# A change to a kernel

A Trainium2 kernel in Tile. Each change is traced through the code before it is run; then its result is given, and at the end why.

## The inputs

From the reference program:

~~~python
D_MODEL = 1024
BATCH = 1
SEQ = 256
DEPTH = 2
GRID_W = 64
CTX_LEN = 256
ATT_HEADS = 8
ATT_HEAD_DIM = 64
ATT_QK_DIM = ATT_HEADS * 2 * ATT_HEAD_DIM
ATT_V_DIM = ATT_HEADS * 2 * ATT_HEAD_DIM
Q_BLOCK = 128
ROPE_BASE = 10000.0
ROPE_PAIRS = ATT_HEAD_DIM // 4
SSD_D_INNER = 2 * D_MODEL
SSD_HEAD_DIM = 64
SSD_HEADS = SSD_D_INNER // SSD_HEAD_DIM
SSD_GROUPS = 8
SSD_STATE = 128
SSD_CONV = 5
SSD_CHUNK = 128
SSD_CONV_DIM = SSD_D_INNER + 2 * SSD_GROUPS * SSD_STATE
D_FF = 4 * D_MODEL
N_BRANCH = 2
N_MOD = 6
IN_DIM = 2 * ATT_QK_DIM + ATT_V_DIM + SSD_D_INNER + SSD_CONV_DIM + 2 * SSD_HEADS + N_BRANCH * D_MODEL
kernel_name = 'hybrid_diffattn_ssd_dit_trunk'
~~~

The reference program's inputs, by name, type and shape:

~~~text
x: float32 [1, 256, 1024]
c: float32 [1, 1024]
ctx: float32 [1, 256, 1024]
c_ctx: float32 [1024]
ada_w: float32 [2, 1024, 6144]
ada_b: float32 [2, 6144]
norm_mix_g: float32 [2, 1024]
w_in: float32 [2, 1024, 11328]
conv_w: float32 [2, 5, 4096]
conv_b: float32 [2, 4096]
dt_bias_f: float32 [2, 32]
dt_bias_b: float32 [2, 32]
a_log_f: float32 [2, 32]
a_log_b: float32 [2, 32]
ssd_d: float32 [2, 32]
ssd_norm_g: float32 [2, 2048]
lambda_q1: float32 [2, 64]
lambda_k1: float32 [2, 64]
lambda_q2: float32 [2, 64]
lambda_k2: float32 [2, 64]
attn_subln_g: float32 [2, 128]
w_attn_o: float32 [2, 1024, 1024]
w_ssd_o: float32 [2, 2048, 1024]
w_out: float32 [2, 1024, 1024]
norm_mlp_g: float32 [2, 1024]
w_mlp1: float32 [2, 1024, 4096]
w_mlp2: float32 [2, 4096, 1024]
final_norm_g: float32 [1024]
~~~

## The kernel

This version passes the check below. Parts that the changes do not touch are left out, as marked.

~~~python
import math
from contextlib import ExitStack
import numpy as np
import concourse.bass as bass
import concourse.tile as tile
from concourse import mybir
from concourse._compat import with_exitstack
F32 = mybir.dt.float32
F32R = mybir.dt.float32r
BF16 = mybir.dt.bfloat16
I32 = mybir.dt.int32
AF = mybir.ActivationFunctionType
ALU = mybir.AluOpType
AX = mybir.AxisListType
PSUM = bass.MemoryType.PSUM
DRAM = bass.MemoryType.DRAM
P = 128
D = 1024
KD = D // P
SEQ = 256
TOK = 512
NT = 4
DEPTH = 2
G = 8
HPG = 4
HD = 64
KF = 4
NV = 8 + 8 + 16 + 160 + 32 + 16 + 1 + 48
VB = 272
@with_exitstack
def trunk(ctx, tc, x_in, c_in, ada_w, wt, wb, pv, rows, consts, fin_g, out):
    nc = tc.nc
    V, A, PE, GP = nc.vector, nc.scalar, nc.tensor, nc.gpsimd
    pool = lambda name, bufs=1, **kw: ctx.enter_context(tc.tile_pool(name=name, bufs=bufs, **kw))
    cp = pool("cp")
    wp = pool("wp")
    hp = pool("hp")
# ... lines 38 to 49 stand in the diff
    def S_tile(i, n=TOK):
        return sp.tile([P, n], F32, tag=f"S{i}", name=f"S{i}")
    def raw_tile(src, n):
        raw = wp.tile([P, n], F32, tag="raw", name="raw", bufs=4)
        nc.sync.dma_start(raw, src)
        return raw
    def load_w(src, n=D, eng=None):
        raw = raw_tile(src, n)
        hi = wp.tile([P, n], F32R, tag="whi", name="whi", bufs=3)
        A.copy(hi, raw)
        lo = wp.tile([P, n], F32R, tag="wlo", name="wlo", bufs=2)
        (eng or GP).tensor_sub(lo, raw, hi.bitcast(F32))
        return hi, lo
    def mm3(ps, w, xs, n, first=True, last=True):
        hi, lo = w
        nk = len(xs)
        for k, (xh, xl) in enumerate(xs):
            ks = slice(k * P, (k + 1) * P)
            PE.matmul(ps, lhsT=hi[:, ks], rhs=xh[:, :n], start=first and k == 0, stop=False)
            PE.matmul(ps, lhsT=hi[:, ks], rhs=xl[:, :n], start=False, stop=False)
            PE.matmul(ps, lhsT=lo[:, ks], rhs=xh[:, :n], start=False, stop=last and k == nk - 1)
    def rsqrt_small(pl, y, x, shp):
        t = pl.tile(shp, F32, tag="nwt", name="nwt", bufs=2)
        V.tensor_scalar(t.bitcast(I32), x.bitcast(I32), 1, None, op0=ALU.logical_shift_right)
        V.tensor_scalar(y.bitcast(I32), t.bitcast(I32), -1.0, float(0x5F3759DF), op0=ALU.mult, op1=ALU.add)
        V.tensor_scalar(x, x, -0.5, None, op0=ALU.mult)
        for _ in range(3):
# ... lines 77 to 117 stand in the diff
    def make_h(pl, xs, rb, aff, bof, T):
        hs = []
        for k in range(KD):
            t = pl.tile([P, T], F32, tag="ht", name="ht", bufs=3)
            V.tensor_mul(t, xs[k][:, :T], rb)
            V.tensor_scalar(t[:, 0:SEQ], t[:, 0:SEQ], aff[:, k, 0:1], bof[:, k, 0:1], op0=ALU.mult, op1=ALU.add)
            if T > SEQ:
                A.activation(t[:, SEQ:T], t[:, SEQ:T], AF.Identity, scale=aff[:, k, 1:2], bias=bof[:, k, 1:2])
            hi = hp.tile([P, TOK], F32R, tag=f"hh{k}", name=f"hh{k}")
            A.copy(hi[:, :T], t)
            lo = hp.tile([P, TOK], F32R, tag=f"hl{k}", name=f"hl{k}")
# ... lines 129 to 155 stand in the diff
        nc.sync.dma_start(t, pv[l])
# ... lines 157 to 166 stand in the diff
        T = TOK if full else SEQ
        ntq = T // P
        chunks = (2, 3, 0, 1) if full else (0, 1)
# ... lines 170 to 175 left out
        lay = ExitStack()
        lp = lay.enter_context(tc.tile_pool(name=f"lp{l}", bufs=1))
        pvl = pvs[l]
        nmg, nlg, sng = pvl[:, 0:8], pvl[:, 8:16], pvl[:, 16:32]
        cw, cb, dch, subg = pvl[:, 32:192], pvl[:, 192:224], pvl[:, 224:240], pvl[:, 240:241]
        modc = modcs[l]
        ada_bias(l, 0, 16, 2)
# ... lines 183 to 189 stand in the diff
            x_spill = []
            for k in range(KD):
                d = dp.tile([P, T], F32, tag=f"xd{k}", name=f"xd{k}")
                nc.sync.dma_start(d, xs[k][:, :T])
                x_spill.append(d)
        ph = ExitStack()
        wk = ph.enter_context(tc.tile_pool(name=f"wk{l}", bufs=1))
        def tmp(tag="th", bufs=3, n=TOK):
            return wk.tile([P, n], F32, tag=tag, name=tag, bufs=bufs)
# ... lines 199 to 204 left out
        V.tensor_reduce(lams, lamp, axis=AX.X, op=ALU.add)
        A.activation(lams, lams, AF.Exp)
        neglam = wk.tile([P, 1], F32, name="neglam")
        V.scalar_tensor_tensor(out=neglam, in0=lams[:, 1:2], scalar=-lam_init, in1=lams[:, 0:1],
                               op0=ALU.add, op1=ALU.subtract)
        subs = wk.tile([P, 1], F32, name="subs")
        V.tensor_scalar(subs, subg, 1.0 - lam_init, None, op0=ALU.mult)
        u = tmp()[:, :NT * 64].rearrange("p (t h) -> p t h", t=NT)
        vt = [[None, None] for _ in range(NT)]
        KP = ((0, 3), (3, 6), (6, 8))
        for j in range(4):
            psv = []
            for t in range(NT):
# ... lines 218 to 224 stand in the diff
                hi, lo = load_w(wb[l, :, o:o + (b - a) * VB], n=(b - a) * VB)
                for t in range(NT):
                    for k in range(a, b):
                        xh, xl = hs[k]
                        r = slice((k - a) * VB, (k - a + 1) * VB)
                        ts_ = slice(t * P, (t + 1) * P)
                        ps = psv[t]
                        PE.matmul(ps[:, :VB], lhsT=xh[:, ts_], rhs=hi[:, r], start=k == 0, stop=False)
# ... lines 233 to 251 left out
        V.scalar_tensor_tensor(out=e, in0=u, scalar=-1.0, in1=u, op0=ALU.mult, op1=ALU.max)
        A.activation(e, e, AF.Exp, scale=-1.0)
        V.tensor_scalar(s2, e, 2.0, None, op0=ALU.add)
# ... lines 255 to 258 left out
        for q in (13, 11, 9, 7, 5, 3, 1):
            V.tensor_mul(dt, dt, s2)
            V.tensor_scalar(dt, dt, 1.0 / q, None, op0=ALU.add)
        V.tensor_scalar(u, u, 0.0, None, op0=ALU.max)
        V.tensor_scalar(e, e, 2.0, None, op0=ALU.mult)
        V.tensor_mul(dt, dt, e)
        V.tensor_add(dt, dt, u)
        ea = wk.tile([P, 64], F32, name="ea")
        A.activation(ea, rowt[:, 64:128], AF.Exp)
# ... lines 268 to 277 stand in the diff
        for dst, mf, mb in ((ecs, Um, Lm), (wst, SLm, SUm), (cdec, ones, ones)):
            ps = pm.tile([P, NT, 64], F32, tag="m", name="ps_cs")
# ... lines 280 to 285 stand in the diff
        V.tensor_scalar(dt4, dt, 0.25, None, op0=ALU.mult)
        dch5 = wk.tile([P, 16], F32, name="dch5")
# ... lines 288 to 294 stand in the diff
            ps = pp.tile([P, TOK], F32, tag="pp", name=name)
            mm3(ps[:, :n], w, hs, n)
            return ps
        def conv_silu(ps, wi, n, tag, bufs):
            ns = n // SEQ
            a = wk.tile([P, TOK], F32, tag=tag, name=tag, bufs=bufs)
            A.activation(a[:, :n], ps[:, :n], AF.Identity, scale=cw[:, wi * 5 + 2:wi * 5 + 3], bias=cb[:, wi:wi + 1])
            av = a[:, :n].rearrange("p (s t) -> p s t", s=ns)
            pv_ = ps[:, :n].rearrange("p (s t) -> p s t", s=ns)
            for j in (0, 1, 3, 4):
                sh = j - 2
                d0, d1 = max(0, -sh), SEQ - max(0, sh)
                V.scalar_tensor_tensor(out=av[:, :, d0:d1], in0=pv_[:, :, d0 + sh:d1 + sh],
                                       scalar=cw[:, wi * 5 + j:wi * 5 + j + 1], in1=av[:, :, d0:d1],
                                       op0=ALU.mult, op1=ALU.add)
            t = tmp()
# ... lines 311 to 317 stand in the diff
            osb = wk.tile([P, 4, P], F32, tag="osb", name="osb", bufs=1)
            tq = list(range(ntq))
            ets = {}
            ats = {}
            def span(t):
                return (0, TOK) if t < 2 else (SEQ, SEQ)
            def scores(t):
                koff, nk = span(t)
# ... lines 326 to 334 stand in the diff
                    A.activation(ex[:, :nk], ps[:, :nk], AF.Exp, scale=0.125, bias=mx[:, c:c + 1],
                                 accum_out=s0a[:, t:t + 1] if c == 0 else mx[:, 2:3])
                    es.append(ex)
                V.reciprocal(mx[:, 3:4], mx[:, 2:3])
                V.scalar_tensor_tensor(out=mx[:, 3:4], in0=mx[:, 3:4], scalar=s0a[:, t:t + 1], in1=neglam,
                                       op0=ALU.mult, op1=ALU.mult)
                V.scalar_tensor_tensor(out=es[0][:, :nk], in0=es[1][:, :nk], scalar=mx[:, 3:4], in1=es[0][:, :nk],
                                       op0=ALU.mult, op1=ALU.add)
                ets[t] = es[0]
            def atr(t):
                koff, nk = span(t)
                pt = pm.tile([P, TOK], F32, tag="m", name="ps_at")
                for kt in range(nk // P):
                    PE.transpose(pt[:, kt * P:(kt + 1) * P], ets[t][:, kt * P:(kt + 1) * P], ident)
                aT = tmp("aT", 2)
                A.copy(aT[:, :nk], pt[:, :nk])
                ats[t] = aT
            def pvm(t):
                koff, nk = span(t)
                po = pm.tile([P, P], F32, tag="m", name="ps_o")
                for kt in range(nk // P):
                    PE.matmul(po, lhsT=ats[t][:, kt * P:(kt + 1) * P], rhs=vt[kt + koff // P][half][:, hc:hc + P],
                              start=kt == 0, stop=kt == nk // P - 1)
                A.activation(osb[:, t, :], po, AF.Square, accum_out=ssa[:, t:t + 1])
                A.copy(osb[:, t, :], po)
            def onorm():
                n = slice(0, ntq)
                y = wk.tile([P, 4], F32, tag="ya", name="ya", bufs=2)
                V.scalar_tensor_tensor(out=s0a[:, n], in0=s0a[:, n], scalar=1e-6, in1=s0a[:, n], op0=ALU.mult, op1=ALU.mult)
                V.scalar_tensor_tensor(out=s0a[:, n], in0=ssa[:, n], scalar=1.0 / P, in1=s0a[:, n], op0=ALU.mult, op1=ALU.add)
                rsqrt_small(wk, y[:, n], s0a[:, n], [P, ntq])
                for t in tq:
                    A.activation(osb[:, t, :], osb[:, t, :], AF.Copy, scale=y[:, t:t + 1])
            def oT():
                pt = pm.tile([P, TOK], F32, tag="m", name="ps_oT")
                for t in tq:
                    PE.transpose(pt[:, t * P:(t + 1) * P], osb[:, t, :], ident)
                if g % 2 == 0:
                    att_d.append(dp.tile([P, 2, T], F32, tag=f"att{g // 2}", name=f"att{g // 2}"))
                ao = tmp("yz", 2)
                A.activation(ao[:, :T], pt[:, :T], AF.Copy, scale=subs)
                nc.sync.dma_start(att_d[g // 2][:, g % 2, :], ao[:, :T])
            xtok = wk.tile([P, NT, 2 * P], F32, tag="xtok", name="xtok")
            btok = wk.tile([P, NT, P], F32, tag="btok", name="btok")
# ... lines 379 to 385 stand in the diff
                    for t in range(NT):
                        PE.transpose(pt[:, t, :], x2[i][:, t * P:(t + 1) * P], ident)
                    A.mul(xtok[:, :, i * P:(i + 1) * P], pt, 0.5)
                pt = pm.tile([P, NT, P], F32, tag="m", name="ps_bt")
                for t in range(NT):
# ... lines 391 to 397 stand in the diff
            def state(t, d, nxt):
                ps = pm.tile([P, HPG, HD], F32, tag="m", name="ps_st")
# ... lines 400 to 420 stand in the diff
                PE.matmul(pcb, lhsT=b2[:, tk], rhs=c2[:, tk], start=True, stop=True)
                cbu = wk.tile([P, P], F32, tag="cbu", name="cbu", bufs=2)
                V.tensor_mul(cbu, pcb, Um)
                cbl = wk.tile([P, P], F32, tag="cbl", name="cbl", bufs=2)
                V.tensor_mul(cbl, pcb, Lm)
                M = wk.tile([P, HPG, P], F32, tag="M", name="M", bufs=2)
                for h in range(HPG):
                    A.activation(M[:, h, :], cbu, AF.Copy, scale=dt4[:, t, 4 * g + h:4 * g + h + 1])
                    V.scalar_tensor_tensor(out=M[:, h, :], in0=cbl, scalar=dt4[:, t, 32 + 4 * g + h:33 + 4 * g + h],
                                           in1=M[:, h, :], op0=ALU.mult, op1=ALU.add)
# ... lines 431 to 457 stand in the diff
                    pt = pm.tile([P, TOK], F32, tag="m", name="ps_yT")
# ... lines 459 to 467 stand in the diff
                    else:
                        sq = tmp()
                        A.activation(sq[:, :T], yz[:, :T], AF.Square)
                        V.tensor_add(ssacc, ssacc, sq[:, :T])
                yz_d.append(yd)
            if full:
                toks(); scores(0); xdec(2, 0); xdec(3, 1); rbuild(2); yield
                cbm(2); state(2, 0, 3); state(3, 1, 2); scores(1); xdec(3, 0); xdec(2, 1); yield
                seg(2); rbuild(3); atr(0); state(3, 0, 0); state(2, 1, 1); cbm(3); scores(2); xdec(0, 0); xdec(1, 1); yield
                seg(3); rbuild(0); pvm(0); atr(1); state(0, 0, 1); state(1, 1, 0); ych(2); scores(3); yield
# ... lines 478 to 495 stand in the diff
                if next(gen, 0) == 0:
                    live.remove(gen)
        def rope(raw, qk):
            sw = tmp("sw", 1).rearrange("p (a n) -> p a n", a=2)
            for b in range(4):
                nc.sync.dma_start(sw[b * 32:(b + 1) * 32], raw[(b ^ 1) * 32:(b ^ 1) * 32 + 32])
# ... lines 502 to 507 stand in the diff
                step()
                x2.append(conv_silu(proj(TOK), 2 * g + i, TOK, f"x2{i}", 2))
            step()
            b2 = conv_silu(proj(TOK), 16 + g, TOK, "b2", 2)
            step()
            c2 = conv_silu(proj(T), 24 + g, T, "c2", 2)
            raw = tmp("rw", 1).rearrange("p (a n) -> p a n", a=2)
            qk = wk.tile([P, 2, TOK], F32, tag="qk", name="qk", bufs=1)
            for i in range(2):
                step()
                n = T if i == 0 else TOK
                ps = proj(n)
# ... lines 520 to 537 stand in the diff
            ps = proj(T)
            t = S_tile(f, T)
            A.activation(t, ps[:, :T], AF.Tanh, scale=0.5)
# ... lines 541 to 548 stand in the diff
        def pair_split(r, dst, scale):
            for i in range(2):
                rv = r[:, i * T:(i + 1) * T]
                if scale is not None:
                    V.tensor_scalar(rv, rv, scale[:, i:i + 1], None, op0=ALU.mult)
                hi, lo = dst(i)
                A.copy(hi, rv)
                (V if i == 0 else GP).tensor_sub(lo, rv, hi.bitcast(F32))
                yield hi, lo
        def h_pair(k):
            hi = hp.tile([P, TOK], F32R, tag=f"hh{k}", name=f"hh{k}")
            lo = hp.tile([P, TOK], F32R, tag=f"hl{k}", name=f"hl{k}")
            return hi[:, :T], lo[:, :T]
        def y_pair(k):
            hi = yp.tile([P, T], F32R, name=f"yh{k}")
            lo = yp.tile([P, T], F32R, name=f"yl{k}")
            return hi, lo
        tgs, att, yzs = [], [], []
        for f in range(KD):
            ps = proj(T)
# ... lines 569 to 574 stand in the diff
        for f in range(KD):
            w = next_w()
            pa = pp.tile([P, TOK], F32, tag="pp", name="ps_ao")
            mm3(pa[:, :T], w, att, T)
# ... lines 579 to 585 stand in the diff
        for f in range(KD):
            t = tgs[f]
            V.scalar_tensor_tensor(out=t, in0=t, scalar=1.0, in1=rbs_sb, op0=ALU.add, op1=ALU.mult)
            pa = pp.tile([P, TOK], F32, tag="pp", name="ps_so")
# ... lines 590 to 601 stand in the diff
        V.tensor_scalar(mod2h, modc[:, 16:24, 0:ns], 0.5, None, op0=ALU.mult)
        aff2 = lp.tile([P, KD, ns], F32, name="aff2")
# ... lines 604 to 609 stand in the diff
            nc.sync.dma_start(xt, x_spill[f])
            w = next_w()
            ps = pp.tile([P, TOK], F32, tag="pp", name="ps_out")
            mm3(ps[:, :T], w, mg, T)
            for s, a, b in segs:
# ... lines 615 to 625 stand in the diff
            cnt[0] += 1
            return V if not full and cnt[0] % 3 == 0 else GP
        for q in range(KF):
            rs = []
            for j in range(8):
                ps = proj(T, alt())
                r = mp.tile([P, T], F32, tag="r", name="r", bufs=3)
                V.tensor_scalar(r, ps[:, :T], 0.0, None, op0=ALU.max)
                V.tensor_mul(r, r, ps[:, :T])
                hi = mp.tile([P, TOK], F32R, tag=f"rh{j}", name=f"rh{j}", bufs=2)
                lo = mp.tile([P, TOK], F32R, tag=f"rl{j}", name=f"rl{j}", bufs=2)
# ... lines 637 to 644 stand in the diff
                w = next_w(alt())
                ps = pp.tile([P, TOK], F32, tag="pp", name="ps_m2")
                mm3(ps[:, :T], w, rs, T)
                for s, a, b in segs:
# ... lines 649 to 658 stand in the diff
                nc.sync.dma_start(out[:, f, :], xs[f])
        lay.close()
def _tiles(w):
    kt, n = w.shape[0] // P, w.shape[1] // P
    return w.reshape(kt, P, n, P).transpose(2, 1, 0, 3)
def _layout(inp):
    f = lambda a: np.ascontiguousarray(np.asarray(a))
    inp = {k: np.asarray(v) for k, v in inp.items()}
# ... lines 667 to 673 left out
    for l in range(DEPTH):
# ... lines 675 to 680 left out
        so = _tiles(inp["w_ssd_o"][l]).reshape(8, P, 2, 8, P).transpose(0, 2, 1, 3, 4)
        wo = _tiles(inp["w_out"][l])
        m1 = _tiles(inp["w_mlp1"][l])
# ... lines 684 to 690 stand in the diff
        t += list(wo)
        for i in range(KF):
            t += list(m1[8 * i:8 * i + 8]) + list(m2[i])
        wts.append(np.stack(t).reshape(len(t), P, D))
        dv = np.concatenate([wi[:, 9216:9280], wi[:, 2048:3072]], 1)
        wbs.append(dv.reshape(KD, P, 4, VB).transpose(1, 2, 0, 3).reshape(P, 4 * KD * VB))
# ... lines 697 to 703 left out
        rws.append(np.broadcast_to(rw, (P, 384)))
    arr["wt"], arr["wb"], arr["pv"], arr["rows"] = f(np.stack(wts)), f(np.stack(wbs)), f(np.stack(pvs)), f(np.stack(rws))
    i = np.arange(P)
    r, cidx = i[:, None], i[None, :]
    masks = [r == cidx, r <= cidx, r >= cidx, r > cidx, r < cidx, r >= 0 * cidx]
    tok = np.arange(SEQ)
    inv = np.float32(10000.0) ** (-np.arange(16, dtype=np.float32) / 16)
# ... lines 711 to 717 stand in the diff
def kernel(**inputs):
    import concourse.bacc as bacc
    from concourse.bass_utils import run_bass_kernel_spmd
# ... lines 721 to 723 left out
    out = nc.dram_tensor("out", (P, KD, SEQ), F32, kind="ExternalOutput").ap()
# ... lines 725 to 729 left out
~~~

## The check

Each version is built for the chip and then run in the instruction-level simulator with its race detector on. The run must end, and the outputs must be finite and agree with the reference within bounds. A version can fail by a data race, a semaphore race, a deadlock, NaN or inf, wrong values, a read of memory that it has not written, or a refusal by the build. The simulator fills memory that was never written with NaN and refuses most reads of bytes that still belong to an earlier tile. Tile gives a tile its slot at its first write; tiles of one tag take their slots in the order in which the code first writes them, while other ready work may be reordered; a deadlock over slots is found when the kernel is built. The race detector takes semaphore waits and drains, with what follows from them, as order. Queue order serves between TensorE's matmuls and transposes, except in the row-tile case below; on another engine it does not order a compute instruction's write after an earlier compute instruction's read, whatever the distance. It also counts as data races, when nothing orders them, two engines on one PSUM bank and 32-partition quadrant, reads included; two matmuls from different row tiles of one tiling mode into one bank and quadrant; and two Pool instructions in which different Q7 cores both read or both write the same 16 partitions, the cores being counted from each operand's start partition. A wait on an engine's compute instruction covers its earlier compute instructions. Most reads of SBUF or PSUM bytes last written under another tensor's name are refused, padding included.

## Change 1, to the kernel above

~~~diff
--- before.py
+++ after.py
@@ -38,12 +38,10 @@
     sp = pool("sp")
     dp = pool("dp", space=DRAM)
     pp = pool("pp", bufs=3, space=PSUM)
-    psc = pool("psc", bufs=2, space=PSUM)
-    pm = pool("pm", bufs=3, space=PSUM)
+    pm = pool("pm", bufs=5, space=PSUM)
     onecol = cp.tile([P, 1], F32, name="onecol")
     V.memset(onecol, 1.0)
-    cact = cp.tile([P, 2, D], F32, name="cact")
-    nc.sync.dma_start(cact, c_in)
+    cact_d = dp.tile([P, 2, D], F32, name="cact_d")
     modcs = []
     for l in range(DEPTH):
         modcs.append(cp.tile([P, 48, 2], F32, name=f"modc{l}"))
@@ -77,41 +75,48 @@
             V.tensor_mul(t, y, y)
             V.tensor_mul(t, t, x)
             V.scalar_tensor_tensor(out=y, in0=t, scalar=1.5, in1=y, op0=ALU.add, op1=ALU.mult)
-    def rstd_bc(pl, acc, T, scale, eps):
+    def rstd_bc(pl, parts, T, scale, eps, table=False):
         nt = T // P
         ps = pm.tile([P, nt], F32, tag="m", name="ps_ss")
         for t in range(nt):
-            PE.matmul(ps[:, t:t + 1], lhsT=acc[:, t * P:(t + 1) * P], rhs=onecol, start=True, stop=True)
+            for i, a in enumerate(parts):
+                PE.matmul(ps[:, t:t + 1], lhsT=a[:, t * P:(t + 1) * P], rhs=onecol, start=i == 0,
+                          stop=i == len(parts) - 1)
         m = pl.tile([P, nt], F32, tag="nm", name="nm")
+        y = pl.tile([P, nt], F32, tag="ny", name="ny")
         V.tensor_scalar(m, ps, scale, eps, op0=ALU.mult, op1=ALU.add)
-        y = pl.tile([P, nt], F32, tag="ny", name="ny")
-        rsqrt_small(pl, y, m, [P, nt])
+        if table:
+            A.activation(m, m, AF.Sqrt)
+            V.reciprocal(y, m)
+        else:
+            rsqrt_small(pl, y, m, [P, nt])
         pb = pm.tile([P, T], F32, tag="m", name="ps_bc")
         for t in range(nt):
             PE.matmul(pb[:, t * P:(t + 1) * P], lhsT=y[:, t:t + 1].to_broadcast([P, P]), rhs=ident,
                       start=True, stop=True)
         return pb
-    def sumsq(pl, accs, src, T, first):
-        if first:
+    def sumsq(pl, accs, src, T, f):
+        if f == 0:
             A.activation(accs, src, AF.Square)
-        else:
-            sq = pl.tile([P, T], F32, tag="sq", name="sq", bufs=2)
-            A.activation(sq, src, AF.Square)
-            V.tensor_add(accs, accs, sq)
-    def ada(l, tiles, streams, split=()):
+            return [accs]
+        sq = pl.tile([P, T], F32, tag="sq", name="sq", bufs=2)
+        A.activation(sq, src, AF.Square)
+        if f == KD - 1:
+            return [accs, sq]
+        V.tensor_add(accs, accs, sq)
+        return [accs]
+    def ada(pl, ca, l, tiles, streams, split=(), load=None):
         for f in tiles:
-            raw = raw_tile(ada_w[l, f], D)
+            raw = (load or raw_tile)(ada_w[l, f], D)
             for s in streams:
-                junk = cp.tile([P, D], BF16, tag="junk", name="junk")
+                junk = pl.tile([P, D], BF16, tag="junk", name="junk", bufs=2)
                 if f in split:
-                    pr = raw if s == streams[-1] else S_pair()
-                    GP.tensor_mul(pr, raw, cact[:, s, :])
+                    pr = pl.tile([P, D], F32, tag="prod", name="prod", bufs=2)
+                    GP.tensor_mul(pr, raw, ca[:, s, :])
                     A.activation(junk, pr, AF.Copy, accum_out=modcs[l][:, f, s:s + 1])
                 else:
-                    V.tensor_tensor_reduce(out=junk, in0=raw, in1=cact[:, s, :], scale=1.0, scalar=0.0,
+                    V.tensor_tensor_reduce(out=junk, in0=raw, in1=ca[:, s, :], scale=1.0, scalar=0.0,
                                            op0=ALU.mult, op1=ALU.add, accum_out=modcs[l][:, f, s:s + 1])
-    def S_pair():
-        return wp.tile([P, D], F32R, tag="whi", name="whi", bufs=3).bitcast(F32)
     def ada_bias(l, f0, f1, ns):
         V.tensor_tensor(modcs[l][:, f0:f1, 0:ns], modcs[l][:, f0:f1, 0:ns],
                         pvs[l][:, 241 + f0:241 + f1].unsqueeze(2).to_broadcast([P, f1 - f0, ns]), op=ALU.add)
@@ -129,27 +134,36 @@
             GP.tensor_sub(lo[:, :T], t, hi[:, :T].bitcast(F32))
             hs.append((hi, lo))
         return hs
-    xs = []
-    for k in range(KD):
-        t = S_tile(k)
-        nc.sync.dma_start(t, x_in[:, k, :])
-        xs.append(t)
     npool = ctx.enter_context(tc.tile_pool(name="np", bufs=1))
     acc = npool.tile([P, TOK], F32, tag="acc", name="acc")
     with tc.tile_pool(name="t0", bufs=1) as t0:
+        cact = t0.tile([P, 2, D], F32, name="cact")
+        nc.sync.dma_start(cact, c_in)
         for s in range(2):
             ct = t0.tile([P, D], F32, tag="ct", name="ct", bufs=2)
             A.activation(ct, cact[:, s, :], AF.Tanh, scale=0.5)
+            V.tensor_scalar(cact[:, s, :], cact[:, s, :], 0.5, None, op0=ALU.mult)
             V.scalar_tensor_tensor(out=cact[:, s, :], in0=ct, scalar=1.0, in1=cact[:, s, :], op0=ALU.add, op1=ALU.mult)
-            GP.tensor_scalar(cact[:, s, :], cact[:, s, :], 0.5, None, op0=ALU.mult)
-        ada(0, range(0, 16), (0, 1), split=(1, 4, 7, 10, 13))
+        def early_raw(src, n):
+            raw = t0.tile([P, n], F32, tag="eraw", name="eraw", bufs=11)
+            nc.sync.dma_start(raw, src)
+            return raw
+        ada(t0, cact, 0, range(0, 16), (0, 1), split=(0, 3, 6, 9, 12), load=early_raw)
+        xs = []
         for k in range(KD):
-            sumsq(t0, acc, xs[k], TOK, k == 0)
-    cst = cp.tile([P, 6 * P + 512], F32, name="cst")
+            t = S_tile(k)
+            nc.sync.dma_start(t, x_in[:, k, :])
+            xs.append(t)
+        for k in range(KD):
+            parts = sumsq(t0, acc, xs[k], TOK, k)
+        V.tensor_add(acc, acc, parts[1])
+        nc.sync.dma_start(cact_d, cact)
+    cst = cp.tile([P, 6 * P + 544], F32, name="cst")
     nc.sync.dma_start(cst, consts)
     ident, Um, Lm, SLm, SUm, ones = (cst[:, i * P:(i + 1) * P] for i in range(6))
     cos = cst[:, 6 * P:6 * P + 256]
     sin = cst[:, 6 * P + 256:6 * P + 512]
+    ind = cst[:, 6 * P + 512:6 * P + 544]
     pvs = []
     for l in range(DEPTH):
         t = cp.tile([P, NV], F32, name=f"pv{l}")
@@ -157,10 +171,6 @@
         pvs.append(t)
     fing = cp.tile([P, KD], F32, name="fing")
     nc.sync.dma_start(fing, fin_g)
-    SLr = cp.tile([P, P], F32R, name="SLr")
-    V.tensor_copy(SLr, SLm)
-    SUr = cp.tile([P, P], F32R, name="SUr")
-    V.tensor_copy(SUr, SUm)
     x_spill = [x_in[:, k, :] for k in range(KD)]
     for l in range(DEPTH):
         full = l < DEPTH - 1
@@ -183,7 +193,8 @@
         aff1 = lp.tile([P, KD, 2], F32, name="aff1")
         V.scalar_tensor_tensor(out=aff1, in0=modc[:, 8:16, :], scalar=1.0,
                                in1=nmg.unsqueeze(2).to_broadcast([P, KD, 2]), op0=ALU.add, op1=ALU.mult)
-        rb = rstd_bc(lp, acc, TOK, 1.0 / D, 1e-6)
+        if l == 0:
+            rb = rstd_bc(lp, [acc], TOK, 1.0 / D, 1e-6)
         with tc.tile_pool(name=f"t1{l}", bufs=1) as t1:
             hs = make_h(t1, xs, rb, aff1, modc[:, 0:8, :], TOK)
         if l > 0:
@@ -218,7 +229,7 @@
                 if t < 2:
                     ps = pp.tile([P, TOK], F32, tag="pp", name="ps_v")
                 else:
-                    ps = psc.tile([P, TOK], F32, tag="sc", name="ps_v2")
+                    ps = pm.tile([P, TOK], F32, tag="m", name="ps_v2")
                 psv.append(ps)
             for a, b in KP:
                 o = j * KD * VB + a * VB
@@ -268,10 +279,6 @@
         V.tensor_scalar(ea, ea, -1.0, None, op0=ALU.mult)
         dta = t256("aT", 2)
         V.tensor_mul(dta, dt, ea.unsqueeze(1).to_broadcast([P, NT, 64]))
-        dth = wk.tile([P, NT, 64], F32R, name="dth")
-        V.tensor_copy(dth, dta)
-        dtl = wk.tile([P, NT, 64], F32R, name="dtl")
-        V.tensor_sub(dtl, dta, dth.bitcast(F32))
         ecs = wk.tile([P, NT, 64], F32, name="ecs")
         wst = wk.tile([P, NT, 64], F32, name="wst")
         cdec = wk.tile([P, NT, 64], F32, name="cdec")
@@ -280,6 +287,27 @@
             PE.matmul(ps[:, :, 0:32], lhsT=mf, rhs=dta[:, :, 0:32], start=True, stop=True)
             PE.matmul(ps[:, :, 32:64], lhsT=mb, rhs=dta[:, :, 32:64], start=True, stop=True)
             A.activation(dst, ps, AF.Exp)
+        lts, csrs = [], []
+        for d in range(2):
+            ps = pm.tile([P, NT, P], F32, tag="m", name="ps_ct")
+            rep = tmp("es", 4).rearrange("p (t l) -> p t l", t=NT)
+            for t in range(NT):
+                V.tensor_copy(rep[:, t, :].rearrange("p (a h) -> p a h", a=4),
+                              dta[:, t, 32 * d:32 * d + 32].unsqueeze(1).to_broadcast([P, 4, 32]))
+                PE.matmul(ps[:, t, :], lhsT=rep[:, t, :], rhs=(Um, Lm)[d], start=True, stop=True)
+            csr = wk.tile([P, NT, P], F32R, name=f"csr{d}")
+            A.copy(csr, ps)
+            lo = tmp("th", 3).rearrange("p (t l) -> p t l", t=NT)
+            V.tensor_sub(lo, ps, csr.bitcast(F32))
+            lt = wk.tile([P, NT, P], F32R, name=f"lt{d}")
+            o64 = ones[0:64].unsqueeze(1).to_broadcast([64, NT, P])
+            A.copy(lt[0:64], o64)
+            A.mul(lt[64:96], csr[64:96].bitcast(F32), -1.0)
+            A.mul(lt[96:128], lo[96:128], -1.0)
+            A.copy(csr[32:64], lo[32:64])
+            A.copy(csr[64:128], ones[64:128].unsqueeze(1).to_broadcast([64, NT, P]))
+            lts.append(lt)
+            csrs.append(csr)
         V.tensor_mul(wst, wst, dt)
         V.tensor_scalar(ecs, ecs, 0.5, None, op0=ALU.mult)
         dt4 = wk.tile([P, NT, 64], F32, name="dt4")
@@ -288,7 +316,7 @@
         V.tensor_scalar(dch5, dch, 0.5, None, op0=ALU.mult)
         sng5 = lp.tile([P, 16], F32, name="sng5")
         V.tensor_scalar(sng5, sng, 0.5, None, op0=ALU.mult)
-        ssacc = lp.tile([P, T], F32, name="ssacc")
+        ssacc = npool.tile([P, TOK], F32, tag="acc", name="ssacc")[:, :T]
         yz_d, att_d = [], []
         def proj(n, eng=None, name="ps_p"):
             w = next_w(eng)
@@ -311,7 +339,7 @@
             A.activation(t[:, :n], a[:, :n], AF.Tanh, scale=0.5)
             V.scalar_tensor_tensor(out=a[:, :n], in0=t[:, :n], scalar=1.0, in1=a[:, :n], op0=ALU.add, op1=ALU.mult)
             return a
-        def mixer(g, x2, b2, c2, qk, z2):
+        def mixer(g, x2, b2, c2, qts):
             half, hc = g // 4, (g % 4) * P
             s0a = wk.tile([P, 4], F32, tag="s0a", name="s0a", bufs=2)
             ssa = wk.tile([P, 4], F32, tag="ssa", name="ssa", bufs=2)
@@ -326,9 +354,12 @@
                 es = []
                 mx = wk.tile([P, 4], F32, tag="mx", name="mx", bufs=4)
                 for c in range(2):
-                    ps = psc.tile([P, TOK], F32, tag="sc", name="ps_sc")
-                    PE.matmul(ps[:, :nk], lhsT=qk[c * HD:(c + 1) * HD, 0, t * P:(t + 1) * P],
-                              rhs=qk[c * HD:(c + 1) * HD, 1, koff:koff + nk], start=True, stop=True)
+                    ps = pm.tile([P, TOK], F32, tag="m", name="ps_sc")
+                    r = slice(c * HD, (c + 1) * HD)
+                    PE.matmul(ps[:, :nk], lhsT=qts[c][:, 0, t * P:(t + 1) * P], rhs=qts[c][:, 1, koff:koff + nk],
+                              start=True, stop=False)
+                    PE.matmul(ps[:, :nk], lhsT=qts[c][r, 0, t * P:(t + 1) * P], rhs=qts[2][r, koff:koff + nk],
+                              start=False, stop=True)
                     V.tensor_reduce(mx[:, c:c + 1], ps[:, :nk], axis=AX.X, op=ALU.max)
                     V.tensor_scalar(mx[:, c:c + 1], mx[:, c:c + 1], -0.125, None, op0=ALU.mult)
                     ex = tmp("es", 4)
@@ -379,7 +410,8 @@
             hf = slice(4 * g, 4 * g + 4)
             hb = slice(32 + 4 * g, 36 + 4 * g)
             Hs, xds, cbs, Es, Ms, Rs = {}, {}, {}, {}, {}, {}
-            ysb = wk.tile([P, NT, HPG, HD], F32, tag="ysb", name="ysb")
+            ysb = wk.tile([P, ntq, HPG, HD], F32, tag="ysb", name="ysb")
+            y1 = wk.tile([P, 2, T], F32, tag="y1", name="y1")
             def toks():
                 for i in range(2):
                     pt = pm.tile([P, NT, P], F32, tag="m", name="ps_xt")
@@ -391,7 +423,7 @@
                     PE.transpose(pt[:, t, :], b2[:, t * P:(t + 1) * P], ident)
                 A.mul(btok, pt, 0.5)
             def xdec(t, d):
-                xd = wk.tile([P, HPG, HD], F32, tag="xd", name="xd", bufs=3)
+                xd = wk.tile([P, HPG, HD], F32, tag="xd", name="xd", bufs=2)
                 V.tensor_tensor(xd, xtok[:, t, :].rearrange("p (h e) -> p h e", h=HPG),
                                 wst[:, t, hf if d == 0 else hb].unsqueeze(2).to_broadcast([P, HPG, HD]), op=ALU.mult)
                 xds[t, d] = xd
@@ -400,21 +432,22 @@
                 PE.matmul(ps, lhsT=btok[:, t, :], rhs=xds[t, d], start=True, stop=True)
                 hh = hf if d == 0 else hb
                 if nxt not in Hs:
-                    Hs[nxt] = wk.tile([P, 2, HPG, HD], F32, tag=f"H{nxt}", name=f"H{nxt}")
-                H = Hs[nxt]
+                    Hs[nxt] = wk.tile([P, 2, HPG, HD] if nxt < 2 else [P, HPG, HD], F32, tag=f"H{nxt}", name=f"H{nxt}")
+                H = Hv(nxt, d)
                 if t == (2, 3)[d]:
-                    A.copy(H[:, d], ps)
+                    A.copy(H, ps)
                 else:
-                    V.tensor_tensor(H[:, d], Hs[t][:, d], cdec[:, t, hh].unsqueeze(2).to_broadcast([P, HPG, HD]), op=ALU.mult)
-                    V.tensor_add(H[:, d], H[:, d], ps)
+                    V.tensor_tensor(H, Hv(t, d), cdec[:, t, hh].unsqueeze(2).to_broadcast([P, HPG, HD]), op=ALU.mult)
+                    V.tensor_add(H, H, ps)
+            def Hv(t, d):
+                return Hs[t][:, d] if t < 2 else Hs[t]
             def rbuild(t):
-                for d, mk in enumerate(((1, -1), (-1, 1))):
-                    for src in (dth, dtl):
-                        R = wk.tile([P, HPG, P], F32R, tag="R", name="R", bufs=4)
-                        GP.affine_select(R, src[:, t, hf if d == 0 else hb].bitcast(F32).unsqueeze(2).to_broadcast([P, HPG, P]),
-                                         pattern=[[0, HPG], [mk[0], P]], compare_op=ALU.is_ge, fill=0.0, base=0,
-                                         channel_multiplier=mk[1])
-                        Rs.setdefault(t, []).append(R)
+                for d in range(2):
+                    R = wk.tile([P, HPG, P], F32R, tag="R", name="R", bufs=4)
+                    for h in range(HPG):
+                        GP.tensor_scalar(R[:, h, :], csrs[d][:, t, :].bitcast(F32), ind[:, 4 * g + h:4 * g + h + 1], None,
+                                         op0=ALU.mult)
+                    Rs.setdefault(t, []).append(R)
             def cbm(t):
                 tk = slice(t * P, (t + 1) * P)
                 pcb = pm.tile([P, P], F32, tag="m", name="ps_cb")
@@ -431,27 +464,38 @@
                 Ms[t] = M
             def seg(t):
                 E = wk.tile([P, HPG, P], F32, tag="E", name="E", bufs=1)
-                pse = pm.tile([P, HPG, P], F32, tag="m", name="ps_sg")
-                for i, lhs in enumerate((SLr, SLr, SUr, SUr)):
-                    PE.matmul(pse, lhsT=lhs, rhs=Rs[t][i], start=i == 0, stop=i == 3)
-                A.activation(E, pse, AF.Exp)
+                pss = []
+                for d in range(2):
+                    pse = pm.tile([P, HPG, P], F32, tag="m", name="ps_sg")
+                    PE.matmul(pse, lhsT=lts[d][:, t, :], rhs=Rs[t][d], start=True, stop=True)
+                    pss.append(pse)
+                A.copy(E, pss[0])
+                V.tensor_tensor(E, E, pss[1], op=ALU.min)
+                A.activation(E, E, AF.Exp)
                 V.tensor_mul(Ms[t], Ms[t], E)
             def ych(t):
                 tk = slice(t * P, (t + 1) * P)
                 M = Ms[t]
-                py = pm.tile([P, HPG, HD], F32, tag="m", name="ps_y")
+                py = pm.tile([P, 2, P], F32, tag="m", name="ps_y")
                 for h in range(HPG):
-                    PE.matmul(py[:, h, :], lhsT=M[:, h, :], rhs=xtok[:, t, h * HD:(h + 1) * HD], start=True, stop=True)
+                    o = (h % 2) * HD
+                    PE.matmul(py[o:o + HD, h // 2, :], lhsT=xtok[:, t, h * HD:(h + 1) * HD], rhs=M[:, h, :],
+                              start=True, stop=True)
                 dirs = [d for d in range(2) if not ((t == 2 and d == 0) or (t == 3 and d == 1))]
                 pz = pm.tile([P, 2, HPG, HD], F32, tag="m", name="ps_z")
                 d0, d1 = dirs[0], dirs[-1] + 1
-                PE.matmul(pz[:, d0:d1], lhsT=c2[:, tk], rhs=Hs[t][:, d0:d1], start=True, stop=True)
-                A.copy(ysb[:, t], py)
+                PE.matmul(pz[:, d0:d1], lhsT=c2[:, tk], rhs=Hs[t] if t >= 2 else Hs[t][:, d0:d1], start=True, stop=True)
+                for i in range(2):
+                    V.scalar_tensor_tensor(out=y1[:, i, tk], in0=x2[i][:, tk], scalar=dch5[:, 2 * g + i:2 * g + i + 1],
+                                           in1=py[:, i, :], op0=ALU.mult, op1=ALU.add)
                 for h in range(HPG):
                     for d in dirs:
-                        V.scalar_tensor_tensor(out=ysb[:, t, h, :], in0=pz[:, d, h, :],
-                                               scalar=ecs[:, t, d * 32 + 4 * g + h:d * 32 + 4 * g + h + 1],
-                                               in1=ysb[:, t, h, :], op0=ALU.mult, op1=ALU.add)
+                        w = ecs[:, t, d * 32 + 4 * g + h:d * 32 + 4 * g + h + 1]
+                        if d == dirs[0]:
+                            A.activation(ysb[:, t, h, :], pz[:, d, h, :], AF.Copy, scale=w)
+                        else:
+                            V.scalar_tensor_tensor(out=ysb[:, t, h, :], in0=pz[:, d, h, :], scalar=w,
+                                                   in1=ysb[:, t, h, :], op0=ALU.mult, op1=ALU.add)
             def yout():
                 yd = dp.tile([P, 2, T], F32, tag=f"yz{g}", name=f"yz{g}")
                 for i in range(2):
@@ -459,9 +503,8 @@
                     for t in tq:
                         PE.transpose(pt[:, t * P:(t + 1) * P], ysb[:, t, 2 * i:2 * i + 2, :], ident)
                     yz = tmp("yz", 2)
-                    V.scalar_tensor_tensor(out=yz[:, :T], in0=x2[i][:, :T], scalar=dch5[:, 2 * g + i:2 * g + i + 1],
-                                           in1=pt[:, :T], op0=ALU.mult, op1=ALU.add)
-                    V.tensor_mul(yz[:, :T], yz[:, :T], z2[i][:, :T])
+                    V.tensor_add(yz[:, :T], y1[:, i, :], pt[:, :T])
+                    V.tensor_mul(yz[:, :T], yz[:, :T], z2s[g][i][:, :T])
                     nc.sync.dma_start(yd[:, i, :], yz[:, :T])
                     if g == 0 and i == 0:
                         A.activation(ssacc, yz[:, :T], AF.Square)
@@ -478,18 +521,20 @@
                 cbm(0); pvm(1); atr(2); ych(3); yield
                 seg(0); rbuild(1); cbm(1); pvm(2); atr(3); yield
                 seg(1); pvm(3); ych(0); yield
-                onorm(); ych(1); yield
-                oT(); yout()
+                ych(1); onorm(); yield
+                oT(); yield
+                yout()
             else:
-                toks(); scores(0); xdec(2, 0); xdec(3, 1); rbuild(0); yield
-                state(2, 0, 3); state(3, 1, 2); xdec(3, 0); xdec(2, 1); yield
-                cbm(0); scores(1); yield
-                state(3, 0, 0); state(2, 1, 1); xdec(0, 0); xdec(1, 1); seg(0); rbuild(1); atr(0); yield
-                state(0, 0, 1); state(1, 1, 0); cbm(1); yield
-                pvm(0); atr(1); seg(1); yield
+                toks(); xdec(2, 0); xdec(3, 1); rbuild(0); yield
+                scores(0); state(2, 0, 3); state(3, 1, 2); xdec(3, 0); xdec(2, 1); yield
+                cbm(0); scores(1); state(3, 0, 0); state(2, 1, 1); yield
+                xdec(0, 0); xdec(1, 1); seg(0); rbuild(1); atr(0); yield
+                state(0, 0, 1); state(1, 1, 0); cbm(1); atr(1); yield
+                pvm(0); seg(1); yield
                 ych(0); pvm(1); yield
                 onorm(); ych(1); yield
-                oT(); yout()
+                oT(); yield
+                yout()
         live = []
         def step():
             for gen in list(live):
@@ -502,6 +547,28 @@
             V.tensor_mul(qk[:, :, 0:SEQ], raw, cos.unsqueeze(1).to_broadcast([P, 2, SEQ]))
             GP.tensor_mul(sw, sw, sin.unsqueeze(1).to_broadcast([P, 2, SEQ]))
             V.tensor_add(qk[:, :, 0:SEQ], qk[:, :, 0:SEQ], sw)
+            q0 = wk.tile([P, 2, TOK], F32R, tag="q0", name="q0")
+            q1 = wk.tile([P, 2, TOK], F32R, tag="q1", name="q1")
+            kl = wk.tile([P, TOK], F32R, tag="kl", name="kl")
+            lo, up = slice(0, HD), slice(HD, P)
+            for dst, a, b in ((q0, lo, up), (q1, up, lo)):
+                A.copy(dst[a, 0, :T], qk[a, 0, :T])
+                V.tensor_sub(dst[b, 0, :T], qk[a, 0, :T], dst[a, 0, :T].bitcast(F32))
+                A.copy(dst[a, 1, :], qk[a, 1, :])
+                GP.tensor_sub(kl[a, :], qk[a, 1, :], dst[a, 1, :].bitcast(F32))
+                A.copy(dst[b, 1, :], qk[a, 1, :])
+            return q0, q1, kl
+        z2s = {}
+        def zproj(g):
+            z2s[g] = []
+            for i in range(2):
+                step()
+                ps = proj(T)
+                t = tmp()
+                A.activation(t[:, :T], ps[:, :T], AF.Tanh, scale=0.5)
+                z = wk.tile([P, T], F32, tag=f"z2{i}", name=f"z2{i}")
+                V.scalar_tensor_tensor(out=z, in0=t[:, :T], scalar=1.0, in1=ps[:, :T], op0=ALU.add, op1=ALU.mult)
+                z2s[g].append(z)
         for g in range(G):
             x2 = []
             for i in range(2):
@@ -520,18 +587,11 @@
                 A.copy(raw[:, i, :], ps[:, 0:SEQ])
                 if n > SEQ:
                     A.copy(qk[:, i, SEQ:], ps[:, SEQ:])
-            rope(raw, qk)
-            z2 = []
-            for i in range(2):
-                step()
-                ps = proj(T)
-                t = tmp()
-                A.activation(t[:, :T], ps[:, :T], AF.Tanh, scale=0.5)
-                z = wk.tile([P, TOK], F32, tag=f"z2{i}", name=f"z2{i}", bufs=2)
-                V.scalar_tensor_tensor(out=z[:, :T], in0=t[:, :T], scalar=1.0, in1=ps[:, :T], op0=ALU.add, op1=ALU.mult)
-                z2.append(z)
-            live.append(mixer(g, x2, b2, c2, qk, z2))
-            ada(l, range(16 + 4 * g, 20 + 4 * g), (0, 1) if full else (0,))
+            qts = rope(raw, qk)
+            if g:
+                zproj(g - 1)
+            live.append(mixer(g, x2, b2, c2, qts))
+        zproj(G - 1)
         m1 = []
         for f in range(KD):
             step()
@@ -541,8 +601,19 @@
             m1.append(t)
         while live:
             step()
-        ada_bias(l, 16, 48, 2 if full else 1)
         ph.close()
+        late = ExitStack()
+        todo = []
+        if full:
+            lt_pool = late.enter_context(tc.tile_pool(name="late", bufs=1))
+            cact = lt_pool.tile([P, 2, D], F32, name="cact2")
+            nc.sync.dma_start(cact, cact_d)
+            todo = [(0, f, (0, 1)) for f in range(16, 48)] + [(1, f, (0, 1)) for f in range(16)]
+            todo += [(1, f, (0,)) for f in range(16, 48)]
+        def more_ada(n=1):
+            for _ in range(min(n, len(todo))):
+                al, f, st = todo.pop(0)
+                ada(lt_pool, cact, al, (f,), st)
         gp = ExitStack()
         gpool = gp.enter_context(tc.tile_pool(name=f"gp{l}", bufs=2))
         yp = gp.enter_context(tc.tile_pool(name=f"yp{l}", bufs=1))
@@ -569,6 +640,7 @@
             t = yp.tile([P, T], F32, name=f"gs{f}")
             A.activation(t, ps[:, :T], AF.Tanh, scale=0.5)
             tgs.append(t)
+            more_ada()
         for j in range(4):
             r = raw_tile(att_d[j].rearrange("p a t -> p (a t)"), 2 * T)
             att += pair_split(r, lambda i: h_pair(2 * j + i), None)
@@ -579,7 +651,8 @@
             V.scalar_tensor_tensor(out=m1[f], in0=m1[f], scalar=1.0, in1=pa[:, :T], op0=ALU.add, op1=ALU.mult)
             r = raw_tile(yz_d[f].rearrange("p a t -> p (a t)"), 2 * T)
             yzs += pair_split(r, lambda i: y_pair(2 * f + i), sng5[:, 2 * f:2 * f + 2])
-        rbs = rstd_bc(lp, ssacc, T, 0.25 / 2048.0, 1e-6)
+            more_ada()
+        rbs = rstd_bc(lp, [ssacc], T, 0.25 / 2048.0, 1e-6)
         rbs_sb = gpool.tile([P, T], F32, name="rbs_sb", bufs=1)
         A.copy(rbs_sb, rbs)
         mg = []
@@ -590,12 +663,15 @@
             for q in range(2):
                 w = next_w()
                 mm3(pa[:, :T], w, yzs[8 * q:8 * q + 8], T, first=q == 0, last=q == 1)
+                more_ada()
             V.tensor_mul(t, t, pa[:, :T])
             V.tensor_add(t, t, m1[f])
             hi, lo = h_pair(f)
             A.copy(hi, t)
             V.tensor_sub(lo, t, hi.bitcast(F32))
             mg.append((hi, lo))
+        if full:
+            ada_bias(0, 16, 48, 2)
         segs = [(0, 0, SEQ)] + ([(1, SEQ, TOK)] if full else [])
         ns = len(segs)
         mod2h = lp.tile([P, KD, ns], F32, name="mod2h")
@@ -604,6 +680,7 @@
         V.scalar_tensor_tensor(out=aff2, in0=modc[:, 32:40, 0:ns], scalar=1.0,
                                in1=nlg.unsqueeze(2).to_broadcast([P, KD, ns]), op0=ALU.add, op1=ALU.mult)
         xs = []
+        warm = lp.tile([P, 1], F32, name="warm")
         acc = npool.tile([P, TOK], F32, tag="acc", name="acc")
         for f in range(KD):
             xt = S_tile(f, T)
@@ -615,11 +692,13 @@
                 V.scalar_tensor_tensor(out=xt[:, a:b], in0=ps[:, a:b], scalar=mod2h[:, f, s:s + 1], in1=xt[:, a:b],
                                        op0=ALU.mult, op1=ALU.add)
             xs.append(xt)
-            sumsq(gpool, acc[:, :T], xt, T, f == 0)
+            parts = sumsq(gpool, acc[:, :T], xt, T, f)
+            if f == 2:
+                A.activation(warm, acc[:, 0:1], AF.Sqrt)
+        ml = ExitStack()
+        rb = rstd_bc(lp, parts, T, 1.0 / D, 1e-6, table=True)
         gp.close()
-        ml = ExitStack()
         mp = ml.enter_context(tc.tile_pool(name=f"mp{l}", bufs=1))
-        rb = rstd_bc(lp, acc, T, 1.0 / D, 1e-6)
         hs = make_h(mp, xs, rb, aff2, modc[:, 24:32, :], T)
         cnt = [0]
         def alt():
@@ -637,8 +716,7 @@
                 A.copy(hi[:, :T], r)
                 V.tensor_sub(lo[:, :T], r, hi[:, :T].bitcast(F32))
                 rs.append((hi, lo))
-                if full and j % 2 == 0:
-                    ada(l + 1, range(4 * q + j // 2, 4 * q + j // 2 + 1), (0, 1))
+                more_ada()
             if q == KF - 1:
                 acc = npool.tile([P, TOK], F32, tag="acc", name="acc")
             for f in range(KD):
@@ -649,10 +727,15 @@
                     V.scalar_tensor_tensor(out=xs[f][:, a:b], in0=ps[:, a:b], scalar=modc[:, 40 + f, s:s + 1],
                                            in1=xs[f][:, a:b], op0=ALU.mult, op1=ALU.add)
                 if q == KF - 1:
-                    sumsq(mp, acc[:, :T], xs[f], T, f == 0)
+                    parts = sumsq(mp, acc[:, :T], xs[f], T, f)
+                else:
+                    more_ada()
+        if full:
+            ada_bias(1, 16, 48, 1)
+        rb = rstd_bc(npool, parts, T, 1.0 / D, 1e-6, table=True)
         ml.close()
+        late.close()
         if not full:
-            rb = rstd_bc(lp, acc, T, 1.0 / D, 1e-6)
             for f in range(KD):
                 V.tensor_mul(xs[f], xs[f], rb)
                 A.activation(xs[f], xs[f], AF.Copy, scale=fing[:, f:f + 1])
@@ -684,7 +767,9 @@
         m2 = _tiles(inp["w_mlp2"][l]).reshape(8, P, KF, 8, P).transpose(2, 0, 1, 3, 4)
         t = []
         for g in range(G):
-            t += [x[2 * g], x[2 * g + 1], b[g], c[g], q[g], k[g], z[2 * g], z[2 * g + 1]]
+            t += [x[2 * g], x[2 * g + 1], b[g], c[g], q[g], k[g]]
+            t += [z[2 * g - 2], z[2 * g - 1]] if g else []
+        t += [z[14], z[15]]
         t += list(ga) + list(gs) + list(ao)
         for i in range(KD):
             t += [so[i, 0], so[i, 1]]
@@ -711,7 +796,7 @@
     ang = np.concatenate([(tok // 64).astype(np.float32)[:, None] * inv, (tok % 64).astype(np.float32)[:, None] * inv], 1)
     cs, sn = np.cos(ang).T, np.sin(ang).T
     arr["consts"] = f(np.concatenate([m.astype(np.float32) for m in masks]
-                                     + [np.tile(cs, (4, 1)), np.concatenate([-sn, sn, -sn, sn], 0)], 1).astype(np.float32))
+                                     + [np.tile(cs, (4, 1)), np.concatenate([-sn, sn, -sn, sn], 0), np.tile(np.eye(32), (4, 1))], 1).astype(np.float32))
     arr["fin_g"] = f(cols(inp["final_norm_g"]))
     return arr
 _ORDER = ["x_in", "c_in", "ada_w", "wt", "wb", "pv", "rows", "consts", "fin_g"]
~~~

### Trace

1. Diff in order.
 - Pool `psc` goes; `pm` has 5 banks, `pp` 3. `cact` moves to `t0`, with DRAM copy `cact_d`.
 - `rstd_bc` takes a list and may use Sqrt; `sumsq` returns parts; `ada` takes a pool, with tags `junk` and `prod`.
 - The prologue uses `eraw` (11 slots). `cst` grows by 32 columns, `ind`. `SLr` and `SUr` go.
 - The layer head builds `rb` only at l == 0. `ps_v2` moves to `pm`.
 - `dth`/`dtl` become `csr`/`lt` [P,4,128] F32R. `ssacc` moves to tag `acc`.
 - `scores` uses `q0`, `q1`, `kl`. `ysb` shrinks, `y1` is new, `xd` has 2 slots, H2/H3 are halved.
 - `rbuild`, `seg`, `ych`, `yout` and the yields are rewritten; `zproj` runs one group late.
 - Late `ada` is spread by `more_ada`; `rstd_bc` moves to the layer end. Host weight order and `consts` follow.

2. PSUM: 3 + 5 = 8 banks. `psv` holds two `pp` and two `m` tiles. `seg` holds two `m`, `ych` two. A carried `rb` holds one across a layer end, where `make_h` reads it. No demand above five at once is forced.

3. Prologue: is `cact` right? `ct = tanh(x/2)`, then x is halved, then `(ct+1)*x/2`, which is silu. `sumsq` for k=0 writes `acc`, k=1..6 add, k=7 returns `[accs, sq]`, and `V.tensor_add(acc, acc, parts[1])` finishes. `cact_d` is written before `cact2` reads it, and Tile tracks the DRAM tile.

4. Does every modulation row exist in time? Layer 0 rows 16..47 need 32 calls: 8 in the gs loop, 8 in ao, 16 in so. That is exactly 32 before `ada_bias(0, 16, 48, 2)`. Layer 1 needs 16 + 32 = 48; the MLP offers 4*8 + 3*8 = 56. Stream 1 of layer 1 rows 16..47 is not read, since `ns` is 1.

5. Segment decay. `rep` column 32a+h holds `dta` of head h, so `ps` row p is the cumulative sum for head p % 32. `csr` becomes hi, lo, ones, ones; `lt` becomes ones, ones, -hi, -lo. `A.mul(lt[64:96], csr[64:96]...)` precedes the overwrite of `csr[64:128]`, and Tile tracks that write after read. With `ind` selecting one head, the product is cs[i] - cs[j]. For i > j the forward term is negative and the reverse one positive, so `ALU.min` takes the right one; the diagonal is 0. Values hold.

6. `ych`: `py[o:o+HD, h//2, :]` gets sum over j of xtok[j,e]*M[j,i], channel (h%2)*64+e of half h//2, matching `x2[i]` rows. The four starts use disjoint regions and accumulate nothing across one another. At t=2, dirs is [1] and `Hs[2]` was written by `state(3, 1, 2)`; at t=3, dirs is [0] and `Hs[3]` by `state(2, 0, 3)`. The first direction writes `ysb` before the second reads it.

7. Lifetimes. Each mixer has 10 segments and each group after the first 8 steps. Segments 9 and 10 of g run in steps 1 and 2 of group g+2. `y1` and `ysb` are next written in segment 4, later. The last case is odd: for mixer 6, `zproj(7)` i=0 runs segment 9 and then writes a new `z20`, while `yout` of 6, in segment 10, still reads the old one. Could this deadlock? The new first write waits, holding one `pp` bank and one `th` slot. `yout(6)` needs `m`, `yz` and `th` slots; two `th` remain and are released by `V.tensor_add`. No cycle: ready work may pass the blocked write.

8. Weights: the host emits x,x,b,c,q,k, then z of g-1, then z14,z15, as `zproj` consumes them. Space in `wk`: two `csr` and two `lt` come to 8 KiB, `q0`/`q1` 8, `kl` 2, `y1` 4, against removals of `dth`/`dtl`, z2, `xd`, H halves, `ssacc`, `cact`, `junk`, `SLr`/`SUr`. Growth is small, and the total cannot be formed.

9. `scores`: K=128 first gives qhi*khi + qlo*khi, because `dst[b, 0]` is the low part and `dst[b, 1]` repeats khi. The K=64 matmul adds qhi*klo. The tiling modes differ (128 rows, then 64), so the named same-mode row-tile race does not literally match.

10. `rope`: `GP.tensor_sub(kl[a, :], qk[a, 1, :], dst[a, 1, :].bitcast(F32))`. First trip a = 0:64: cores 0-3 serve partitions 0-63, as in any full instruction. Second trip a = 64:128: the operands start at partition 64. Counted from the operand's start, core 0 serves 64-79, core 1 80-95, up to core 3 on 112-127. Every other Pool instruction printed spans 128 partitions, where core 4 serves 64-79. So against such an instruction, different cores read and write the same 16 partitions.

11. Is there an order? Next in the Pool stream come the weight splits, `(eng or GP).tensor_sub(lo, raw, hi.bitcast(F32))`, on full tiles. That one waits for `A.copy(hi, raw)`, for the DMA of `raw`, and for PE's release of the `wlo` slot. None waits for `kl[64:128]`, which only `scores` consumes later, and the buffers are distinct, so no dependency arises. On the other side, `kl[up]` waits for ACT's copy of `dst[up, 1]` and V's rope add. V waited on the Pool multiply of `sw`, which covers earlier Pool work, but weight splits issued between carry no such link. The Trainium skill's GPSIMD page says consecutive Pool instructions are no barrier between cores and that a core starts its next share as soon as its own is done. So core 0 may be in `kl` at 64-79 while core 4 works on a neighbouring split there.

12. `GP.tensor_scalar` in `rbuild` spans all 128 partitions, so cores agree with the weight splits; but it too meets `kl[up]` unordered when a mixer runs beside the next group's `rope`.

13. Weighing: values, row counts, slots and first writes hold. The unclosed place is the Pool subtraction at start partition 64, met in group 0 of layer 0 beside the next weight split. The check counts such core overlaps as data races. The doubt is whether an order comes from a wait in unprinted code. Forecast: a data race.

Verdict before the run: it fails with a data race (chance of passing: 40 in 100).

### Result

The version passed the check.

## Why change 1 passed

A near version read memory that it had not written, or went out of bounds:

~~~text
RuntimeError: Attempt to read data for sbuf tensor modc1_79 (id: 8) accessed memory that's partially uninitialized
~~~

From that version to this one:

~~~diff
--- before.py
+++ after.py
@@ -729,5 +729,5 @@
                 if q == KF - 1:
                     parts = sumsq(mp, acc[:, :T], xs[f], T, f)
-                elif f % 2:
+                else:
                     more_ada()
         if full:
~~~

The thin place is the supply of late modulation rows, which code counts alone decide. `todo` holds 32 layer-0 entries. Layer 0 pops 8 in the `gs` loop, 8 in the `ao` loop and 16 in the `so` loop, so `ada_bias(0, 16, 48, 2)` finds all of them written. Then 48 layer-1 entries remain. The MLP pops one per `j`, 4 × 8 = 32, and the `else:` before `more_ada()` pops 8 in each of the three rounds before `KF - 1`, 24 more. The 56 calls cover 48, and `min(n, len(todo))` makes the spare eight harmless.

With `elif f % 2:` those rounds give only 3 × 4 = 12, so 44 entries are popped and rows 44 to 47 of stream 0 stay unwritten. `ada_bias(1, 16, 48, 1)` adds in place over rows 16 to 47, hence the refusal of a partially uninitialized `modc1`. The rule is the check's: most reads of memory never written are refused, and this in-place add is such a read. Stream 1 of rows 16 to 47 in layer 1 is also unwritten, but `ada_bias` there takes `ns` of 1 and that layer uses only stream 0 of those rows.

On a chip. No chip run of this version is shown, and a pass in the simulator leaves that open.

The trace in hindsight. Step 4 had the deciding count, 56 against 48, right. Step 11 went wrong: "None waits for `kl[64:128]`" was inferred from distinct buffers and a few named dependencies, and step 13 turned that into a data race. Step 12 made the same unsupported claim for `rbuild`, calling its meeting with `kl[up]` unordered without showing such a pair. The core overlap of step 10 is real in kind: `kl[up]` starts at partition 64, so core 0 serves 64 to 79, where a full tile uses core 4. What was not shown is a pair left without order.

The printed code gives part of the answer: `kl[up]` waits on ACT's copy, which follows the rope add, which waits on the Pool multiply of `sw`; a wait on an engine's compute instruction covers that engine's earlier compute instructions. For full-tile Pool work issued beside or after it, no printed line names the wait, so a race there was a possibility to weigh, not a finding. The passing version contains these lines, and its run reported no race. Which wait orders the later pair is not shown by the run.

To carry over. When work is spread over loops through a queue that pops at most one item per call, count the calls that precede each reader against the items that reader needs, including the rounds a condition skips.
